# A change to a kernel

A Trainium2 kernel in raw Bass. Each change is traced through the code before it is run; then its result is given, and at the end why.

## The inputs

From the reference program:

~~~python
D_MODEL = 1024
BATCH = 1
SEQ = 512
DEPTH = 2
GRID_W = 64
CTX_LEN = 256
N_MIXERS = 4
N_PER_TYPE = tuple(len(range(m, DEPTH, N_MIXERS)) for m in range(N_MIXERS))
NORM_EPS = 1e-6
CHUNK = 64
HG_DK = 128
HG_HEADS = D_MODEL // HG_DK
HG_DV = D_MODEL // HG_HEADS
HG_WIDTH = HG_HEADS * HG_DK
AT_HD = 64
AT_HEADS = D_MODEL // AT_HD
AT_KV_HEADS = AT_HEADS // 4
AT_GROUP = AT_HEADS // AT_KV_HEADS
AT_Q_DIM = AT_HEADS * AT_HD
AT_KV_DIM = AT_KV_HEADS * AT_HD
AT_QKV_DIM = AT_Q_DIM + 2 * AT_KV_DIM
AT_WINDOW = 128
AT_BLOCK = 128
ROPE_BASE = 10000.0
AXIS_DIM = AT_HD // 2
RT_DK = 256
RT_HEADS = D_MODEL // RT_DK
RT_DV = 2 * RT_DK
RT_QK_DIM = RT_HEADS * RT_DK
RT_V_DIM = RT_HEADS * RT_DV
RT_IN_DIM = 2 * RT_QK_DIM + 2 * RT_V_DIM
RW_HEAD = 64
RW_HEADS = D_MODEL // RW_HEAD
RW_DECAY_LORA = max(32, int(round(1.8 * D_MODEL ** 0.5 / 32)) * 32)
RW_AAA_LORA = max(32, int(round(1.8 * D_MODEL ** 0.5 / 32)) * 32)
RW_GN_EPS = 64e-5
D_FF = 2816
F32 = jnp.float32
~~~

The reference program's inputs, by name, type and shape:

~~~text
x: float32 [1, 512, 1024]
c: float32 [1, 1024]
ctx: float32 [1, 256, 1024]
c_ctx: float32 [1024]
ada_w: float32 [2, 1024, 6144]
ada_b: float32 [2, 6144]
norm1_g: float32 [2, 1024]
norm2_g: float32 [2, 1024]
ffn_w_up: float32 [2, 1024, 5632]
ffn_conv_w: float32 [2, 3, 3, 2816]
ffn_conv_b: float32 [2, 2816]
ffn_w_down: float32 [2, 2816, 1024]
hg_w_in: float32 [1, 1024, 5120]
hg_lb_logits: float32 [3, 1024]
hg_norm_g: float32 [1, 128]
hg_w_out: float32 [1, 1024, 1024]
at_w_qkv: float32 [1, 1024, 1536]
at_b_qkv: float32 [1, 1536]
at_sink: float32 [1, 16]
at_w_out: float32 [1, 1024, 1024]
rt_w_in: float32 [0, 1024, 6144]
rt_decay_exp: float32 [0, 2, 4]
rt_w_out: float32 [0, 2048, 1024]
rw_mix: float32 [0, 6, 1024]
rw_w_rkv: float32 [0, 3, 1024, 1024]
rw_w0: float32 [0, 2, 1024]
rw_w1: float32 [0, 2, 1024, 64]
rw_w2: float32 [0, 2, 64, 1024]
rw_a0: float32 [0, 2, 1024]
rw_a1: float32 [0, 2, 1024, 64]
rw_a2: float32 [0, 2, 64, 1024]
rw_g1: float32 [0, 1024, 160]
rw_g2: float32 [0, 160, 1024]
rw_k_k: float32 [0, 1024]
rw_k_a: float32 [0, 1024]
rw_r_k: float32 [0, 16, 64]
rw_ln_w: float32 [0, 1024]
rw_ln_b: float32 [0, 1024]
rw_w_out: float32 [0, 1024, 1024]
final_norm_g: float32 [1024]
~~~

## The kernel

This version passes the check below. Parts that the changes do not touch are left out, as marked.

~~~python
from contextlib import ExitStack
import concourse.bass as bass
from concourse import mybir
F32 = mybir.dt.float32
F32R = mybir.dt.float32r
BF16 = mybir.dt.bfloat16
U8 = mybir.dt.uint8
ALU = mybir.AluOpType
ACT = mybir.ActivationFunctionType
AX = mybir.AxisListType
P = 128
D = 1024
KC = D // P
CTX, LAT = 256, 512
TOK = CTX + LAT
NCH = TOK // P
CCH = CTX // P
FF = 2816
FC = FF // P
GROUPS = (8, 8, 6)
HEADS = 8
GRID_H, GRID_W = LAT // 64, 64
EPS = 1e-6
LEVELS = 7
AT_SCALE = 64 ** -0.5
FWD = list(range(NCH))
BWD = list(range(CCH - 1, -1, -1)) + list(range(NCH - 1, CCH - 1, -1))
assert sum(GROUPS) == FC
PC0, PL0, PE0 = 512 - CTX, 512, 512 + LAT
HG0, HG1 = 128, 128 + TOK
HG_HALVES = [(slice(HG0, 512), slice(0, 384)), (slice(512, HG1), slice(384, TOK))]
T_HG, T_HGO = 0, 5 * HEADS
T_FF0 = T_HGO + KC
FF_TILES = 2 * FC + len(GROUPS) * KC
T_AT = T_FF0 + FF_TILES
T_ATO = T_AT + 12
T_FF1 = T_ATO + KC
TILES = T_FF1 + FF_TILES
ADA_GROUPS = 24
ADA_FIRST = 4
NB = 3
AHEAD = 2
SH1, SC1, G1, SH2, SC2, G2 = range(6)
SMALL = {}
# ... lines 45 to 49 left out
NSMALL = _at
class Tally:
    def __init__(self, base=0):
        self.n = base
    def add(self, n=1):
        self.n += n
        return self
    def now(self, back=0):
        return self.n - back
    def some(self, back=0):
        return self.n - back > 0
    def times(self, m, plus):
        return m * self.n + plus
    def half(self, back=0, unit=1):
        return unit * ((self.n - back + 1) // 2)
def trunk(nc, small_in, x_in, ada_in, w_in, ident_in, masks_in, rope_in, rot_in, tri_in, out):
    ctx = ExitStack()
    with ctx:
        def sb(name, shape, dt=F32, scope=ctx):
            return scope.enter_context(nc.sbuf_tensor(name, shape, dt))
        def sem(name):
            return ctx.enter_context(nc.semaphore(name))
        X = sb("X", [P, KC, TOK])
        with ExitStack() as s:
            PT = [[sb(f"PT{i}{b}", [P, 4, 4, P], F32, s) for b in range(2)] for i in range(2)]
            PT5 = [sb(f"PT5{i}", [P, 4, 2, P], F32, s) for i in range(2)]
            PB = [sb(f"PB{i}", [P, 5 * P + 1], F32, s) for i in range(3)]
        HH = sb("HH", [P, KC, TOK], F32R)
        HL = sb("HL", [P, KC, TOK], F32R)
        Y = sb("Y", [P, KC, TOK])
        with ExitStack() as s:
            WR = [sb(f"WR{i}", [P, KC, P], F32, s) for i in range(NB)]
        WL = [sb(f"WL{i}", [P, KC, P], F32R) for i in range(NB)]
        WH = [sb(f"WH{i}", [P, KC, P], F32R) for i in range(NB)]
# ... lines 84 to 86 left out
        AR = [sb(f"ada_raw{i}", [P, 2, 512]) for i in range(4)]
# ... lines 88 to 90 left out
        sqrt_set = sb("sqrt_set", [P, 1])
        masks = sb("masks", [P, LEVELS + 1, P], U8)
        small = sb("small", [P, NSMALL])
        sig_c = sb("sig_c", [P, KC, 2])
# ... lines 95 to 104 left out
        def part(name):
            a, b = SMALL[name]
            return small[:, a:b]
# ... lines 108 to 117 left out
        with ExitStack() as s:
            FD = [sb(f"FD{i}", [P, 2, TOK], F32, s) for i in range(2)]
            KK = [sb(f"KK{i}", [P, 2, TOK], F32, s) for i in range(2)]
            QQ = [sb(f"QQ{i}", [P, 2, TOK], F32, s) for i in range(2)]
            Q = sb("Q", [P, TOK], F32, s)
            VT = sb("VT", [P, TOK], F32, s)
            V = sb("V", [P, TOK], F32, s)
            RF = sb("RF", [P, TOK], F32, s)
            RB = sb("RB", [P, TOK], F32, s)
            PS = sb("PS", [P, TOK], F32, s)
            SF = sb("SF", [P, NCH - 1, P], F32, s)
            SB = sb("SB", [P, NCH - 1, P], F32, s)
            KL = [sb(f"KL{i}", [P, TOK], F32, s) for i in range(2)]
        with ExitStack() as s:
            GH = sb("GH", [P, max(GROUPS), TOK], F32R, s)
            GL = sb("GL", [P, max(GROUPS), TOK], F32R, s)
            UW = (GRID_H + 2) * (GRID_W + 2)
            UP = [sb(f"UP{i}", [P, UW + CTX + 2], F32, s) for i in range(2)]
            ACC = [sb(f"ACC{i}", [P, TOK], F32, s) for i in range(2)]
            row2 = sb("row2", [P, 512], F32, s)
        with ExitStack() as s:
            KH = [sb(f"KH{i}", [P, TOK], F32R, s) for i in range(2)]
            KO = [sb(f"KO{i}", [P, TOK], F32R, s) for i in range(2)]
            QH = [sb(f"QH{i}", [P, 4, LAT], F32R, s) for i in range(2)]
            QO = [sb(f"QO{i}", [P, 4, LAT], F32R, s) for i in range(2)]
            AVT = sb("AVT", [P, TOK], F32, s)
            AV = [sb(f"AV{i}", [P, NCH, P], F32, s) for i in range(2)]
            KX = sb("KX", [P, CTX], F32, s)
            RAW = [sb(f"RAW{i}", [P, LAT], F32, s) for i in range(2)]
            ROT = sb("ROT", [P, LAT], F32, s)
# ... lines 148 to 155 left out
        SLOT = [ctx.enter_context(nc.psum_tensor(f"slot{i}", [P, 1024], F32)) for i in range(2)]
        MA = ctx.enter_context(nc.psum_tensor("MA", [P, 1024], F32))
        MB = ctx.enter_context(nc.psum_tensor("MB", [P, 1024], F32))
        LAT_SLOTS = [t[:, a:a + LAT] for t in (SLOT[0], SLOT[1], MA) for a in (0, 512)]
        NS = len(LAT_SLOTS)
        mask_stage = Y[:, 6:8, :].rearrange("p c t -> p (c t)")[:, 0:(LEVELS + 1) * P]
        SQ = [Y[:, 0, :], Y[:, 1, :]]
        SSQ = Y[:, 2, :]
        NT = [Y[:, 3, :], Y[:, 4, :]]
# ... lines 165 to 199 left out
        BACK, FORE = 0, 1
        def ada_row(n):
            return row0 if n < ADA_FIRST else RB if n < ADA_FIRST + HEADS else row2
        def of_level(t, at, tokens, s):
            whole = t[:, :, :]
            return bass.AP(whole.tensor, whole.offset + at, [list(whole.ap[0]), [2 * s, tokens // (2 * s)], [TOK + s, 2], [1, s]])
        def half(t, plane, s, which):
            return t[:, plane, :].rearrange("p (n two s) -> p n two s", two=2, s=s)[:, :, which, :]
        def total(t, plane, s, which):
            return half(t, plane, s, which)[:, :, 0:1]
        def spread_totals(t, plane, s, which):
            return total(t, plane, s, which).to_broadcast([P, TOK // (2 * s), s])
        def padded(u):
            return u[:, 0:UW].rearrange("p (h w) -> p h w", w=GRID_W + 2), u[:, UW:]
        def window(bi):
            first = max(bi - 1, 0)
            return first, min(bi + 1, LAT // P - 1) - first + 1
        UNITS = [(i, bi, r, half) for i in range(2) for bi in range(LAT // P) for r in range(4) for half in range(2)]
        PAIRS = len(UNITS) // 2
        BLOCKS = PAIRS // 4
        LEAD = 2
        NPB = len(PB)
        def chunks(u):
            return 2 + window(UNITS[u][1])[1]
        def fifths(u):
            return sum(1 for j in range(0, u, 4) if chunks(j) == 5)
        def spans(layer_tokens):
            lat = (slice(PL0, PE0), slice(CTX, TOK), 0)
            return [(slice(PC0, PL0), slice(0, CTX), 1), lat] if layer_tokens == TOK else [lat]
        def pieces_after():
            after, n, t = {}, 4 * ADA_FIRST, 5
# ... lines 231 to 245 left out
        PIECES = pieces_after()
# ... lines 247 to 258 left out
            def load_piece(n):
                i = n - 4 * ADA_FIRST
                if i >= 4:
                    sp.wait_ge(pair_used, i // 2 - 1)
                sp.dma_start(AR[i % 4][:, :, :], ada_in[n].rearrange("p (f o) -> p f o", f=2)).then_inc(piece_in[i % 4], 16)
# ... lines 264 to 282 left out
            def split_heads():
                pool.wait_ge(tile_done, T_HGO)
                for h in range(HEADS - 1):
                    pool.wait_ge(y_ready, h + 1)
                    pool.tensor_scalar(HH[:, h, :], Y[:, h, :], 1.0, 0.0, ALU.mult, ALU.add).then_inc(early_hi, 1)
                    pool.wait_ge(early_hi, h + 1)
                    pool.tensor_tensor(HL[:, h, :], Y[:, h, :], HH[:, h, :].bitcast(F32), ALU.subtract).then_inc(early_lo, 1)
            split_heads()
            def sink_columns():
                pool.wait_ge(nsink_ready, 1)
                for u in range(len(UNITS)):
                    i, bi, r, part = UNITS[u]
                    hd, n = i * 8 + part * 4 + r, chunks(u)
                    if u >= NPB:
                        pool.wait_ge(p_turned, u - NPB + 1)
                    pool.tensor_scalar(PB[u % NPB][:, n * P:n * P + 1], nsink[:, hd:hd + 1], 1.0, 0.0, ALU.mult, ALU.add).then_inc(sink_col, 1)
                    if u >= 3:
                        scaled_probs(u - 3)
                for u in range(len(UNITS) - 3, len(UNITS)):
                    scaled_probs(u)
            def scaled_probs(u):
                n = chunks(u) * P
                pool.wait_ge(rden_ready, u + 1)
                pool.tensor_scalar(PB[u % NPB][:, 0:n], PB[u % NPB][:, 0:n], rden[u % 4][:, :], 1.0, ALU.mult, ALU.mult).then_inc(probs_scaled, 1)
# ... lines 307 to 309 left out
        def _(pe):
            mm = nc.tensor.matmul
            turn = nc.tensor.transpose
            tile, rows, pieces, stats, sums, parts = Tally(), Tally(), Tally(), Tally(), Tally(), Tally()
            def chunk(c):
                return slice(PC0 + c * P, PC0 + (c + 1) * P)
            def begin_tile(s):
                assert tile.now() % 2 == s
                tile.add()
                pe.wait_ge(w_split, tile.now())
                if tile.some(2):
                    pe.wait_ge(evacuated[s], tile.half(2))
            def products(s, half, k, hi, lo, kn=KC, hg=False):
                po, to = HG_HALVES[half] if hg else spans(TOK)[half][:2]
                w = tile.now(1) if (tile.now(1)) % 2 == s else tile.now(2)
                mm(SLOT[s][:, po], WH[w % NB][:, k, :], hi[:, k, to], start=(k == 0), stop=False)
                mm(SLOT[s][:, po], WH[w % NB][:, k, :], lo[:, k, to], start=False, stop=False)
                last = mm(SLOT[s][:, po], WL[w % NB][:, k, :], hi[:, k, to], start=False, stop=(k == kn - 1))
                if half == 1 and k == kn - 1:
                    last.then_inc(tile_done, 1)
            def both_halves(s, k, hi, lo, kn=KC):
                w = tile.now(1) if (tile.now(1)) % 2 == s else tile.now(2)
                for part, (wt, x) in enumerate(((WH, hi), (WH, lo), (WL, hi))):
                    for po, to, _ in spans(TOK):
                        last = mm(SLOT[s][:, po], wt[w % NB][:, k, :], x[:, k, to], start=(k == 0 and part == 0), stop=(k == kn - 1 and part == 2))
                if k == kn - 1:
                    last.then_inc(tile_done, 1)
            def half_tile(s, half, hi, lo, kn=KC, hg=False):
                for k in range(kn):
                    products(s, half, k, hi, lo, kn, hg)
            def first_tiles(tokens, tokens1=None, hg=False):
                for s in range(2):
                    begin_tile(s)
                done = parts.now()
                parts.add(KC)
                for k in range(KC):
                    pe.wait_ge(lo_ready, done + k + 1)
                    for s in range(2):
                        for half in range(2) if (tokens, tokens1 or tokens)[s] == TOK else (1,):
                            products(s, half, k, HH, HL, hg=hg)
            def full_tile(s, tokens, hi, lo, kn=KC, hg=False):
                begin_tile(s)
                if tokens == TOK and not hg:
                    for k in range(kn):
                        both_halves(s, k, hi, lo, kn)
                    return
                if tokens == TOK:
                    half_tile(s, 0, hi, lo, kn, hg)
                half_tile(s, 1, hi, lo, kn, hg)
            def third_tile(tokens, hg=False):
                begin_tile(0)
                for k in range(KC):
                    if tokens == TOK and not hg:
                        both_halves(0, k, HH, HL)
                    else:
                        for half in range(2) if tokens == TOK else (1,):
                            products(0, half, k, HH, HL, hg=hg)
            def more_tiles(pairs, tokens, hi, lo, kn=KC):
                for _ in range(pairs):
                    full_tile(0, tokens, hi, lo, kn)
                    full_tile(1, tokens, hi, lo, kn)
            def ada_turn():
                pe.wait_ge(ada_copied, rows.now())
                if rows.some(1):
                    pe.wait_ge(ada_ready, rows.now(1))
                for m in range(4):
                    last = mm(MB[:, 512 + 2 * m:514 + 2 * m], ada_row(rows.now(1))[:, m * P:(m + 1) * P], fold[:, :], start=True, stop=True)
                last.then_inc(ada_turned, 1)
            def ada_products(src, k):
                for f in range(4):
                    c = 2 * k + f
                    last = mm(MB[32 * f:32 * f + 32, 0:512], silu_w[:, c, :], src(f), start=(k == 0), stop=(k == 2))
                return last
            def ada_pair(k):
                i = pieces.now()
                pieces.add(2)
                for j in range(i, i + 2):
                    pe.wait_ge(piece_in[j % 4], 16 * (j // 4 + 1))
                ada_products(lambda f: AR[(i + f // 2) % 4][:, f % 2, :], k).then_inc(pair_used, 1)
                if k == 2:
                    rows.add()
            def ada_tiles(trips, tokens, hi, lo, kn=KC):
                for _ in range(trips):
                    for j in range(4):
                        begin_tile(j % 2)
                        for k in range(kn):
                            both_halves(j % 2, k, hi, lo, kn)
                            if j % 2 and k == 3:
                                ada_pair(j - 1)
                    ada_turn()
            def token_sums(src, first, dst=MA):
                stats.add()
                for c in range(first, NCH):
                    last = mm(dst[:, c:c + 1], src[:, c * P:(c + 1) * P], ones[:, :], start=True, stop=True)
                last.then_inc(ss_ready, 1)
            def spread(first):
                pe.wait_ge(rstd_ready, stats.now())
                for c in range(first, NCH):
                    last = mm(MB[:, chunk(c)], rstd6[:, c:c + 1].to_broadcast([P, P]), ident[:, :], start=True, stop=True)
                last.then_inc(rstd_spread, 1)
            def keep_busy(n):
                for _ in range(n):
                    mm(MA[:, 512:768], ident[:, :], small[:, 0:256], start=True, stop=True)
            def norm_pe(first, more=True):
                sums.add(KC - 1)
                if more:
                    keep_busy(6)
                pe.wait_ge(sq_added, sums.now())
                pe.wait_ge(ada_ready, rows.now())
                token_sums(SSQ, first)
                if more:
                    keep_busy(1)
                spread(first)
                if more:
                    keep_busy(7)
            pe.wait_ge(silu_ready, 1)
            for g in range(ADA_FIRST):
                pe.wait_ge(ada0_in[g], 16 if g else 64)
                for k in (0, 2):
                    if g == 0:
                        last = ada_products(lambda f: AR[k + f // 2][:, f % 2, :], k)
                    else:
                        last = ada_products(lambda f: AD0[:, 4 * g - 4 + k + f // 2, f % 2, :], k)
                last.then_inc(ada0_used, 1)
                rows.add()
                if g == 0:
                    pe.wait_ge(fold_ready, 1)
                ada_turn()
                if g == ADA_FIRST - 2:
                    sums.add(KC - 1)
                    pe.wait_ge(sq_added, sums.now())
                    token_sums(SSQ, 0)
            pe.wait_ge(ada_ready, rows.now())
            spread(0)
            level, head, scored, mixed = Tally(), Tally(), Tally(), Tally()
            def level_scores(b, n):
                if n != 0:
                    level.add()
                    pe.wait_ge(level_ready, level.now())
                if n >= 0:
                    mixed.add()
                    pe.wait_ge(keys_mixed, mixed.now())
                if scored.some(0):
                    pe.wait_ge(scores_read, scored.now())
                scored.add()
                for c in range(NCH):
                    t = slice(c * P, (c + 1) * P)
                    if n < 0:
                        last = mm(MA[:, chunk(c)], KL[1][:, t], Q[:, t], start=True, stop=True)
                    else:
                        last = mm(MA[:, chunk(c)], KL[n % 2][:, t], of_level(QQ[b], c * P, P, 2 ** n), start=True, stop=True)
                last.then_inc(scores_done, 1)
            def value_turn(b):
                for c in range(NCH):
                    last = turn(MB[:, chunk(c)], VT[:, c * P:(c + 1) * P], ident[:, :])
                last.then_inc(v_turned, 1)
            def key_value(b):
                pe.wait_ge(kq_final, head.now())
                pe.wait_ge(ada_ready, rows.now())
                pe.wait_ge(v_ready, head.now())
                for plane, dst in ((0, MB), (1, MA)):
                    if dst is MA:
                        pe.wait_ge(scores_read, scored.now())
                    for c in range(NCH):
                        last = turn(dst[:, chunk(c)], KK[b][:, plane, c * P:(c + 1) * P], ident[:, :])
                    last.then_inc(k_turned, 1)
                for n, (kt, dst, order) in enumerate(((RF, MB, FWD), (RB, MA, BWD))):
                    pe.wait_ge(kt_ready, head.times(2, n - 1))
                    for c in order[:-1]:
                        t = slice(c * P, (c + 1) * P)
                        last = mm(dst[:, chunk(c)], kt[:, t], V[:, t], start=True, stop=True)
                    last.then_inc(kv_done, 1)
            def outputs(b):
                pe.wait_ge(states_ready, head.times(2, 0))
                for c in range(NCH):
                    t = slice(c * P, (c + 1) * P)
                    f, k = FWD.index(c), BWD.index(c)
                    last = mm(MB[:, chunk(c)], V[:, t], PS[:, t], start=True, stop=(f == 0 and k == 0))
                    if f > 0:
                        last = mm(MB[:, chunk(c)], SF[:, f - 1, :], QQ[b][:, FORE, t], start=False, stop=(k == 0))
                    if k > 0:
                        last = mm(MB[:, chunk(c)], SB[:, k - 1, :], QQ[b][:, BACK, t], start=False, stop=True)
                last.then_inc(o_done, 1)
            def head_sums():
                pe.wait_ge(o_squared, head.now())
                pe.wait_ge(o_evac, head.now())
                token_sums(RF, 0, MB)
            def head_spread():
                spread(0)
            def head_step(b, parity, tail=True, project=True):
                def between(n):
                    if tail and n == 0:
                        key_value(1 - b)
                    if tail and n == 1:
                        outputs(1 - b)
                    if n == 2:
# ... lines 506 to 525 left out
                for n in range(10):
                    if project:
                        s = (parity + n // 2) % 2
                        if n % 2 == 0:
                            begin_tile(s)
                        half_tile(s, n % 2, HH, HL, hg=True)
                    elif 2 <= n < HEADS + 1:
                        pe.wait_ge(early_lo, n - 1)
                        head_products(n - 2)
                    between(n)
            def head_products(k):
                for s in range(2):
                    for half in range(2):
                        products(s, half, k, HH, HL)
            first_tiles(TOK, hg=True)
            third_tile(TOK, hg=True)
            for j in range(3, 5):
                full_tile(j % 2, TOK, HH, HL, hg=True)
            head_step(0, 1, tail=False)
            for _ in range(3):
# ... lines 546 to 561 left out
            def feed_forward():
                gated.add(2)
                for g, n in enumerate(GROUPS):
# ... lines 565 to 577 left out
                    if g < 2:
                        ada_tiles(1, TOK, GH, GL, n)
                        more_tiles(1, TOK, GH, GL, n)
                    else:
                        more_tiles(KC // 2 - 1, TOK, GH, GL, n)
            norm_pe(0)
# ... lines 584 to 586 left out
            def value_turns(dst):
                for c in range(NCH):
                    last = turn(dst[:, chunk(c)], AVT[:, c * P:(c + 1) * P], ident[:, :])
                last.then_inc(v_turned, 1)
            def at_projections():
                first_tiles(TOK, LAT)
                third_tile(LAT)
                full_tile(1, LAT, HH, HL)
                full_tile(0, LAT, HH, HL)
                full_tile(1, TOK, HH, HL)
                full_tile(0, TOK, HH, HL)
                pe.wait_ge(evacuated[1], tile.half(1))
                value_turns(MB)
                for j in range(4):
                    full_tile((j + 1) % 2, LAT, HH, HL)
                full_tile(1, TOK, HH, HL)
            def at_scores_of(k):
# ... lines 604 to 607 left out
                first, n = window(bi)
                q = slice(bi * P, (bi + 1) * P)
                lat = slice(CTX + first * P, CTX + (first + n) * P)
                for po, to in ((slice(PC0, PL0), slice(0, CTX)), (slice(PL0, PL0 + n * P), lat)):
                    for e, (a, b) in enumerate(((QH, KH), (QH, KO), (QO, KH))):
                        for part, S in enumerate((MB, MA)):
                            hp = slice(64 * part, 64 * part + 64)
                            last = mm(S[:, po], a[i][hp, r, q], b[i][hp, to], start=(e == 0), stop=(e == 2))
                last.then_inc(at_scores, 2)
            def at_turn(u):
# ... lines 618 to 623 left out
                if chunks(u) == 5:
                    if u % 4 == 0 and fifths(u):
                        pe.wait_ge(last_ready, fifths(u))
                    at = (2 * (r % 2) + part) * P
                    last = turn(SLOT[1][:, at:at + P], PB[u % NPB][:, 4 * P:5 * P], ident[:, :])
                last.then_inc(p_turned, 1)
            def at_values(v, cs):
                i, bi, _, _ = UNITS[8 * v]
                first, n = window(bi)
                at = [0, 1] + [CCH + first + j for j in range(n)]
                if cs[0] == 0:
                    pe.wait_ge(pt_ready, 8 * v + 8)
# ... lines 636 to 639 left out
                for c in cs:
                    for part in range(2):
                        hp = slice(64 * part, 64 * part + 64)
                        probs = PT[v % 2][part][:, c, :, :] if c < 4 else PT5[v % 2][:, :, part, :]
                        last = mm(SLOT[1][hp, 512:1024], AV[i][:, at[c], hp], probs, start=(c == 0), stop=(c == n + 1))
                if cs[-1] == n + 1:
                    last.then_inc(pv_done, 1)
# ... lines 647 to 671 left out
            def lat_begin():
                tile.add()
                pe.wait_ge(w_split, tile.now())
                f = lat.now()
                lat.add()
                if f >= NS:
                    pe.wait_ge(slot_free[f % NS], f // NS)
                return f, tile.now(1)
            def lat_products(opened, k, kn, hi, lo):
                f, w = opened
                dst, t = LAT_SLOTS[f % NS], slice(CTX, TOK)
                mm(dst, WH[w % NB][:, k, :], hi[:, k, t], start=(k == 0), stop=False)
                mm(dst, WH[w % NB][:, k, :], lo[:, k, t], start=False, stop=False)
                last = mm(dst, WL[w % NB][:, k, :], hi[:, k, t], start=False, stop=(k == kn - 1))
                if k == kn - 1:
                    last.then_inc(tile_done, 1)
# ... lines 688 to 720 left out
        def _(act):
# ... lines 722 to 725 left out
            def split_high(last):
                while high.now() <= min(last, TILES - 1):
                    t = high.now()
                    act.wait_ge(w_in_done[t % NB], 16 * (t // NB + 1))
                    go(WH[t % NB][:, :, :], WR[t % NB][:, :, :], ACT.Copy).then_inc(w_hi_done, 1)
                    high.add()
            def next_tile():
                split_high(tile.now() + AHEAD)
                tile.add()
                act.wait_ge(tile_done, tile.now())
# ... lines 736 to 739 left out
            def skip_tiles(n):
                split_high(tile.now() + n - 1 + AHEAD)
                tile.add(n)
            def token_std(scale, first, src=MA):
                stats.add()
                act.wait_ge(ss_ready, stats.now())
                go(std6[:, first:NCH], src[:, first:NCH], ACT.Sqrt, bias=eps_t[:, :], scale=scale).then_inc(std_ready, 1)
            def square(c, t):
                if c >= 2:
                    act.wait_ge(sq_added, added.now() + max(1, c - 2))
                go(SQ[c % 2][:, t], X[:, c, t], ACT.Square).then_inc(sq_ready, 1)
            def norm_act(tokens, shift, tiles=None, early=False, ring=None):
                t = slice(TOK - tokens, TOK)
                for c in range(KC if tiles is not None else 0):
                    if c == 1:
                        go(sqrt_set[:, :], eps_t[:, :], ACT.Sqrt)
                    if tiles is not None:
                        split_high(tiles + c + AHEAD)
                        if ring is None:
                            act.wait_ge(evacuated[c % 2], tiles // 2 + c // 2 + 1)
                        else:
                            act.wait_ge(slot_free[(ring + c) % NS], (ring + c) // NS + 1)
                    square(c, t)
# ... lines 763 to 769 left out
                for c in range(KC):
# ... lines 771 to 773 left out
                    act.wait_ge(normed, norms.now())
                    for _, to, v in spans(tokens):
                        last = go(HH[:, c, to], NT[c % 2][:, to], ACT.Identity, bias=ada[:, shift + c, v:v + 1])
                    last.then_inc(hi_ready, 1)
            def ada_copy():
                rows.add()
                act.wait_ge(pair_used, rows.times(2, -2 * ADA_FIRST))
                go(ada_row(rows.now(1))[:, 0:512], MB[:, 0:512], ACT.Copy).then_inc(ada_copied, 1)
            rows = Tally(ADA_FIRST)
            def mixer_hi(tokens, first=0):
                t = slice(TOK - tokens, TOK)
                for c in range(first, KC):
                    go(HH[:, c, t], Y[:, c, t], ACT.Copy).then_inc(hi_ready, 1)
            head = Tally()
            def decays(b, plane, s):
                next_tile()
                go(FD[b][:, plane, :], SLOT[s][:, HG0:HG1], ACT.Sigmoid)
                go(KK[b][:, 1 - plane, :], SLOT[s][:, HG0:HG1], ACT.Sigmoid, scale=-1.0).then_inc(evacuated[s], 1)
            def query(s, h):
                next_tile()
                go(Q[:, :], SLOT[s][:, HG0:HG1], ACT.Copy, scale=oml[:, h:h + 1]).then_inc(evacuated[s], 1)
            mixes, scores = Tally(), Tally()
            def mix_keys(b, n):
                s = 2 ** n
                mixes.add()
                if n:
                    act.wait_ge(keys_ready, mixes.now(1))
                if n or scores.some():
                    act.wait_ge(scores_done, scores.times(LEVELS + 1, n))
                for plane in range(2):
                    k = KL[n % 2][:, :].rearrange("p (n two s) -> p n two s", two=2, s=s)[:, :, plane, :]
                    last = go(k, half(KK[b], plane, s, plane), ACT.Copy)
                last.then_inc(keys_mixed, 1)
            def values(s):
                next_tile()
                go(VT[:, :], SLOT[s][:, HG0:HG1], ACT.Copy).then_inc(evacuated[s], 1)
            def gate(s, h):
                next_tile()
                go(Y[:, h, :], SLOT[s][:, HG0:HG1], ACT.Sigmoid).then_inc(gate_sig, 1)
            def value_copy(b):
                act.wait_ge(v_turned, head.now())
                go(V[:, :], MB[:, PC0:PE0], ACT.Copy).then_inc(v_ready, 1)
            def key_copies():
                for n, (dst, src) in enumerate(((RF, MB), (RB, MA))):
                    act.wait_ge(k_turned, head.times(2, n - 1))
                    go(dst[:, :], src[:, PC0:PE0], ACT.Copy).then_inc(kt_ready, 1)
            def output_copies():
                act.wait_ge(o_done, head.now())
                go(RF[:, :], MB[:, PC0:PE0], ACT.Square).then_inc(o_squared, 1)
                go(V[:, :], MB[:, PC0:PE0], ACT.Copy, scale=hgn).then_inc(o_evac, 1)
            def head_step(b, parity, h, tail=True, project=True):
                s = parity
                mix_keys(b, 0)
# ... lines 827 to 856 left out
            for c in range(KC):
                square(c, slice(0, TOK))
            added.add(KC - 1)
            for g in range(ADA_FIRST):
# ... lines 861 to 864 left out
            split_high(1)
            norm_act(TOK, SH1 * KC, early=True)
            decays(0, FORE, 0)
            decays(0, BACK, 1)
# ... lines 869 to 882 left out
            def feed_forward(tokens):
                freed.add(2)
                def body(i, adds):
                    for b in range(2):
# ... lines 887 to 893 left out
                        if tokens == TOK:
                            go(cx[:, 1:1 + CTX], SLOT[0][:, PC0:PL0], ACT.Copy)
                        t0 = TOK - tokens
                        go(ACC[b][:, t0:TOK], SLOT[0][:, PE0 - tokens:PE0], ACT.Identity, scale=cw[b][:, 4:5], bias=cw[b][:, 9:10]).then_inc(evacuated[0], 1)
# ... lines 898 to 914 left out
            def lat_feed_forward():
# ... lines 916 to 932 left out
                def gate_chunk(i, b, back):
                    f = lat.now(1 + 2 * back)
                    act.wait_ge(conv_done, conv_n.now(back))
                    go(ACC[b][:, CTX:TOK], ACC[b][:, CTX:TOK], ACT.Gelu).then_inc(gelu_done, 1)
                    act.wait_ge(slot_free[f % NS], f // NS + 1)
                    go(GH[:, i, CTX:TOK], ACC[b][:, CTX:TOK], ACT.Copy).then_inc(g_hi, 1)
                for g, n in enumerate(GROUPS):
# ... lines 940 to 946 left out
                    if g < len(GROUPS) - 1:
                        skip_tiles(KC)
                    else:
                        tile.add(KC)
            conv_n, freed = Tally(), Tally()
# ... lines 952 to 955 left out
            def raw(s, j):
                if j % 6 > 0:
                    next_tile()
                n = j - j // 6
                if n >= 2:
                    act.wait_ge(roped, n - 1)
                go(RAW[n % 2][:, :], SLOT[s][:, PL0:PE0], ACT.Identity, bias=bqkv[:, j:j + 1]).then_inc(evacuated[s], 1)
            def rounded(i, j):
                act.wait_ge(rope_sum, 5 * i + j + 1)
                dst = KH[i][:, CTX:TOK] if j == 0 else QH[i][:, j - 1, :]
                go(dst, RAW[(5 * i + j) % 2][:, :], ACT.Copy).then_inc(rope_hi, 1)
            def value_copy_at(i, src):
                vals.add()
                act.wait_ge(v_turned, vals.now())
                go(AV[i][:, :, :], src[:, PC0:PE0].rearrange("p (c f) -> p c f", f=P), ACT.Copy).then_inc(v_ready, 1)
            def projected(i):
                next_tile()
                if i == 1:
                    act.wait_ge(roped, 1)
                go(KX[:, :], SLOT[0][:, PC0:PL0], ACT.Identity, bias=bqkv[:, i * 6:i * 6 + 1])
                raw(0, i * 6)
                if i == 1:
# ... lines 978 to 981 left out
                next_tile()
                go(AVT[:, :], SLOT[1][:, PC0:PE0], ACT.Identity, bias=bqkv[:, i * 6 + 5:i * 6 + 6]).then_inc(evacuated[1], 1)
                rounded(i, 4)
            def at_exp(u):
                n = chunks(u) * P + 1
                act.wait_ge(row_max, u + 1)
                act.wait_ge(sink_col, u + 1)
                go(PB[u % NPB][:, 0:n], PB[u % NPB][:, 0:n], ACT.Exp, scale=-1.0, bias=nmax[u % 4][:, :], accum_out=den[u % 4][:, :]).then_inc(probs_ready, 1)
            def at_copy(u):
                _, _, r, part = UNITS[u]
                v = u // 8
                act.wait_ge(p_turned, u + 1)
                if v >= 2 and u % 8 == 0:
                    act.wait_ge(pv_done, v - 1)
                go(PT[v % 2][part][:, :, r, :], SLOT[0][:, 512 * part:512 * part + 512].rearrange("p (c q) -> p c q", q=P), ACT.Copy).then_inc(pt_ready, 1)
                if chunks(u) == 5 and u % 4 == 3:
                    go(PT5[v % 2][:, r - 1:r + 1, :, :], SLOT[1][:, 0:512].rearrange("p (r h q) -> p r h q", r=2, h=2), ACT.Copy).then_inc(last_ready, 1)
            def attention():
                at_exp(0)
                at_exp(1)
                value_copy_at(1, SLOT[0])
                for u in range(2, 2 * LEAD):
                    at_exp(u)
                for k in range(PAIRS):
                    at_copy(2 * k)
                    at_copy(2 * k + 1)
                    for u in range(2 * k + 2 * LEAD, min(2 * k + 2 * LEAD + 2, len(UNITS))):
                        at_exp(u)
# ... lines 1010 to 1019 left out
        def _(dve):
# ... lines 1021 to 1024 left out
            def split_low(last):
                while low.now() <= min(last, TILES - 1):
                    t = low.now()
                    dve.wait_ge(w_hi_done, t + 1)
                    tt(WL[t % NB][:, :, :], WR[t % NB][:, :, :], WH[t % NB][:, :, :].bitcast(F32), ALU.subtract).then_inc(w_split, 1)
                    low.add()
            def mark(ins):
                steps.add()
                ins.then_inc(dve_step, 1)
            def settle():
                dve.wait_ge(dve_step, steps.now())
            def link(ins):
                mark(ins)
                settle()
# ... lines 1039 to 1057 left out
            def ada_add(j):
                dve.wait_ge(ada_turned, rows.now())
                tt(ada[:, j:j + 4, :], MB[:, 512:520].rearrange("p (m v) -> p m v", v=2),
                   ada_b[:, j:j + 4].unsqueeze(2).to_broadcast([P, 4, 2]), ALU.add).then_inc(ada_ready, 1)
            def add_square(c, tokens):
                t = slice(TOK - tokens, TOK)
                if c == 0:
                    return
                dve.wait_ge(sq_ready, squares.now() + c + 1)
                if c > 1:
                    dve.wait_ge(sq_added, added.now())
                added.add()
                tt(SSQ[:, t], SQ[0][:, t] if c == 1 else SSQ[:, t], SQ[c % 2][:, t], ALU.add).then_inc(sq_added, 1)
            def token_rstd(first):
                stats.add()
                dve.wait_ge(std_ready, stats.now())
                nc.vector.reciprocal(rstd6[:, first:NCH], std6[:, first:NCH]).then_inc(rstd_ready, 1)
# ... lines 1075 to 1085 left out
            def norm_dve(tokens, gain, scale, shift, early=False):
                t = slice(TOK - tokens, TOK)
                squares.add(KC)
                if scale is not None:
# ... lines 1090 to 1099 left out
                def scaled(c):
                    if c >= 2:
                        dve.wait_ge(lo_ready, lows + c - 1)
                    for po, to, v in spans(tokens):
                        last = stt(NT[c % 2][:, to], X[:, c, to], coef[:, c, v:v + 1], MB[:, po], ALU.mult, ALU.mult)
                    last.then_inc(normed, 1)
                def low(c):
                    his.add()
                    dve.wait_ge(hi_ready, his.now())
                    for _, to, v in spans(tokens):
                        last = stt(HL[:, c, to], NT[c % 2][:, to], ada[:, shift + c, v:v + 1], HH[:, c, to].bitcast(F32), ALU.add, ALU.subtract)
                    last.then_inc(lo_ready, 1)
                scaled(0)
# ... lines 1113 to 1120 left out
            def mixer_lo(tokens, first=0):
                t = slice(TOK - tokens, TOK)
                for c in range(first, KC):
                    his.add()
                    dve.wait_ge(hi_ready, his.now())
                    tt(HL[:, c, t], Y[:, c, t], HH[:, c, t].bitcast(F32), ALU.subtract).then_inc(lo_ready, 1)
            def residual(tokens, gate):
                for c in range(KC):
                    split_low(tile.now() + AHEAD)
                    tile.add()
                    dve.wait_ge(tile_done, tile.now())
                    for po, to, v in spans(tokens):
                        last = stt(X[:, c, to], SLOT[c % 2][:, po], ada[:, gate + c, v:v + 1], X[:, c, to], ALU.mult, ALU.add)
                    last.then_inc(evacuated[c % 2], 1)
            def last_residual(tokens, gate):
                for c in range(KC):
                    split_low(tile.now() + AHEAD)
                    tile.add()
                    dve.wait_ge(tile_done, tile.now())
                    for po, to, v in spans(tokens):
                        last = stt(X[:, c, to], SLOT[c % 2][:, po], ada[:, gate + c, v:v + 1], X[:, c, to], ALU.mult, ALU.add)
                    last.then_inc(evacuated[c % 2], 1)
                    if c > 0:
                        add_square(c - 1, tokens)
                add_square(KC - 1, tokens)
            head, level = Tally(), Tally()
            def forget(b, parity, h):
                tile.add(2)
                dve.wait_ge(evacuated[parity], tile.half())
                tile.add()
                dve.wait_ge(evacuated[1 - parity], tile.half())
                tile.add(2)
                f = FD[b][:, :, :].rearrange("p d t -> p (d t)")
                link(ts(f, f, oml[:, h:h + 1], lbv[:, h:h + 1], ALU.mult, ALU.add))
            def decayed_queries(b):
                mark(tt(QQ[b][:, :, :], Q[:, :].unsqueeze(1).to_broadcast([P, 2, TOK]), FD[b][:, :, :], ALU.mult))
            def diagonal(b):
                level.add()
                tt(KL[1][:, :], KK[b][:, 0, :], KK[b][:, 1, :], ALU.add).then_inc(level_ready, 1)
            def merge_keys(b, n):
                s = 2 ** n
                settle()
                mixed.add()
                dve.wait_ge(keys_mixed, mixed.now())
                k, f = KK[b], FD[b]
                tt(half(k, 0, s, 0), half(k, 0, s, 0), spread_totals(f, FORE, s, 1), ALU.mult)
                last = tt(half(k, 1, s, 1), half(k, 1, s, 1), spread_totals(f, BACK, s, 0), ALU.mult)
                last.then_inc(keys_ready, 1)
            mixed = Tally()
            def merge_queries(b, n, done):
                s = 2 ** n
                dve.wait_ge(scores_done, done)
                q, f = QQ[b], FD[b]
                tt(half(q, FORE, s, 1), half(q, FORE, s, 1), spread_totals(f, FORE, s, 0), ALU.mult)
                last = tt(half(q, BACK, s, 0), half(q, BACK, s, 0), spread_totals(f, BACK, s, 1), ALU.mult)
                if n < LEVELS - 1:
                    level.add()
                    last.then_inc(level_ready, 1)
                else:
                    last.then_inc(kq_final, 1)
            def merge_totals(b, n):
                if n < LEVELS - 1:
                    dve.wait_ge(level_ready, level.now())
                else:
                    dve.wait_ge(kq_final, head.now())
                s = 2 ** n
                for plane in (FORE, BACK):
                    mark(tt(total(FD[b], plane, s, 0), total(FD[b], plane, s, 0), total(FD[b], plane, s, 1), ALU.mult))
            taken = Tally()
            def take(n):
                taken.add()
                dve.wait_ge(scores_done, taken.now())
                if taken.some(1):
                    dve.wait_ge(scores_read, taken.now(1))
                for c in range(2):
                    t = slice(c * TOK // 2, (c + 1) * TOK // 2)
                    last = nc.vector.copy_predicated(
                        PS[:, t].rearrange("p (c t) -> p c t", t=P), masks[:, n:n + 1, :].to_broadcast([P, NCH // 2, P]),
                        MA[:, PC0 + t.start:PC0 + t.stop].rearrange("p (c t) -> p c t", t=P))
                last.then_inc(scores_read, 1)
            def states(b):
                settle()
                for n, (st, plane, src, order) in enumerate(((SF, FORE, MB, FWD), (SB, BACK, MA, BWD))):
                    dve.wait_ge(kv_done, head.times(2, n - 1))
                    for j, c in enumerate(order[:-1]):
                        kv = src[:, PC0 + c * P:PC0 + (c + 1) * P]
                        if j == 0:
                            ins = cp(st[:, 0, :], kv)
                        else:
                            ins = stt(st[:, j, :], st[:, j - 1, :], FD[b][:, plane, c * P:c * P + 1], kv, ALU.mult, ALU.add)
                        if j < NCH - 2:
                            link(ins)
                    ins.then_inc(states_ready, 1)
            def head_out(h):
                dve.wait_ge(rstd_spread, stats.now())
                link(tt(V[:, :], V[:, :], MB[:, PC0:PE0], ALU.mult))
                y = Y[:, h:h + 1, :].rearrange("p o t -> p (o t)")
                tt(y, y, V[:, :], ALU.mult).then_inc(y_ready, 1)
            def gate(s, h):
                dve.wait_ge(gate_sig, gates.add().now())
                y = Y[:, h:h + 1, :].rearrange("p o t -> p (o t)")
                tt(y, y, SLOT[s][:, HG0:HG1], ALU.mult).then_inc(evacuated[s], 1)
            gates = Tally()
            def head_step(b, parity, h, j0, tail=True, project=True):
                forget(b, parity, h)
                first = tile.now()
# ... lines 1227 to 1234 left out
                head.add()
                take(LEVELS)
                for n in range(LEVELS):
                    merge_keys(b, n)
                    if tail and n == 0:
# ... lines 1240 to 1243 left out
                    if project and n in (0, 2, 3, 4):
                        split_low(first + (3 if n == 0 else n + 2))
                rows.add()
                ada_add(j0)
                if project:
                    gate(parity, h + 1)
            norm_dve(TOK, norm_g[0][:, 0, :], SC1 * KC, SH1 * KC, early=True)
            dve.wait_ge(masks_in_done, 16)
            mark(cp(masks[:, :, :].rearrange("p n t -> p (n t)"), mask_stage))
# ... lines 1253 to 1268 left out
            def feed_forward(tokens):
# ... lines 1270 to 1274 left out
                def body(i, adds, col=None):
                    for b in range(2):
# ... lines 1277 to 1285 left out
                        for j, k in enumerate(taps):
# ... lines 1287 to 1293 left out
                            if j < len(taps) - 1:
                                link(ins)
                            else:
                                ins.then_inc(conv_done, 1)
                        tile.add()
# ... lines 1299 to 1325 left out
                def gate_mult(b, back):
                    f = lat.now(1 + 2 * back)
                    dve.wait_ge(gelu_done, conv_n.now(back))
                    dve.wait_ge(tile_done, tile.now(2 * back))
                    tt(ACC[b][:, CTX:TOK], ACC[b][:, CTX:TOK], LAT_SLOTS[f % NS], ALU.mult).then_inc(slot_free[f % NS], 1)
                def gate_low(i, b, back):
                    dve.wait_ge(g_hi, conv_n.now(back))
                    tt(GL[:, i, CTX:TOK], ACC[b][:, CTX:TOK], GH[:, i, CTX:TOK].bitcast(F32), ALU.subtract).then_inc(g_lo, 1)
# ... lines 1334 to 1393 left out
            SWAP = [(p + 16) % 32 for p in range(32)]
            def rope_sums(n):
                b = n % 2
                i, j = n // 5, n % 5
                dve.wait_ge(evacuated[j % 2], (T_AT + 6 * i + j) // 2 + 1)
                link(nc.vector.stream_shuffle(ROT[:, :], RAW[b][:, :], SWAP))
                mark(tt(RAW[b][:, :], RAW[b][:, :], rope[:, 0, :], ALU.mult))
                mark(tt(ROT[:, :], ROT[:, :], rope[:, 1, :], ALU.mult))
                settle()
                tt(RAW[b][:, :], RAW[b][:, :], ROT[:, :], ALU.add).then_inc(rope_sum, 1)
            def rope_low(n):
                i, j = n // 5, n % 5
                hi, lo = (KH[i][:, CTX:TOK], KO[i][:, CTX:TOK]) if j == 0 else (QH[i][:, j - 1, :], QO[i][:, j - 1, :])
                dve.wait_ge(rope_hi, n + 1)
                tt(lo, RAW[n % 2][:, :], hi.bitcast(F32), ALU.subtract).then_inc(roped, 1)
# ... lines 1409 to 1421 left out
            def edges(bi):
                at = 5 if bi == 0 else 0
                return edge[:, at * P:(at + 2 + window(bi)[1]) * P]
            def masked_max(u):
                i, bi, r, part = UNITS[u]
                hd, n = i * 8 + part * 4 + r, chunks(u)
                dve.wait_ge(at_scores, u + 1 + (u + 1) % 2)
                if u >= NPB:
                    dve.wait_ge(p_turned, u - NPB + 1)
                if u >= 4:
                    dve.wait_ge(probs_ready, u - 3)
                nc.vector.tensor_tensor_reduce(PB[u % NPB][:, 0:n * P], (MB, MA)[part][:, PC0:PC0 + n * P], edges(bi), -AT_SCALE,
                                               nsink[:, hd:hd + 1], ALU.add, ALU.min, nmax[u % 4][:, :]).then_inc(row_max, 1)
            def inverse_sum(u):
                dve.wait_ge(probs_ready, u + 1)
                if u >= 4:
                    dve.wait_ge(probs_scaled, u - 3)
                nc.vector.reciprocal(rden[u % 4][:, :], den[u % 4][:, :]).then_inc(rden_ready, 1)
            def at_evac(v):
                i, bi, _, _ = UNITS[8 * v]
                dve.wait_ge(pv_done, v + 1)
                cp(Y[:, i * 4:i * 4 + 4, CTX + bi * P:CTX + (bi + 1) * P], SLOT[1][:, 512:1024].rearrange("p (r q) -> p r q", q=P)).then_inc(at_out, 1)
# ... lines 1444 to 1464 left out
def kernel(**inputs):
# ... lines 1466 to 1471 left out
    def cols(v):
        return np.ascontiguousarray(v.reshape(-1, P).T)
    def tiles(w):
        k, n = w.shape
        if k < D:
            w = np.concatenate([w, np.zeros((D - k, n), w.dtype)])
        return w.reshape(KC, P, n // P, P).transpose(2, 1, 0, 3)
# ... lines 1479 to 1489 left out
    def feed(layer):
        up, down = a["ffn_w_up"][layer], a["ffn_w_down"][layer]
        u, v = tiles(up[:, :FF]), tiles(up[:, FF:])
        out, at = [], 0
        for n in GROUPS:
            for c in range(at, at + n):
                out += [u[c:c + 1], v[c:c + 1]]
            out.append(tiles(down[at * P:(at + n) * P]))
            at += n
        return out
# ... lines 1500 to 1527 left out
    rope = np.stack([np.tile(np.cos(ang).T, (2, 1)), np.tile(np.sin(ang).T, (2, 1))], axis=1).astype(f)
# ... lines 1529 to 1542 left out
    aps = [nc.dram_tensor(f"in_{n}", v.shape, mybir.dt.from_np(v.dtype), kind="ExternalInput").ap() for n, v in arrays.items()]
    out = nc.dram_tensor("out", (P, KC, LAT), F32, kind="ExternalOutput").ap()
# ... lines 1545 to 1549 left out
~~~

## The check

Each version is built for the chip and then run in the instruction-level simulator with its race detector on. The run must end, and the outputs must be finite and agree with the reference within bounds. A version can fail by a data race, a semaphore race, a deadlock, NaN or inf, wrong values, a read of memory that it has not written, or a refusal by the build. The simulator fills memory that was never written with NaN and refuses most reads of bytes that still belong to an earlier tile.

## Change 1, to the kernel above

~~~diff
--- before.py
+++ after.py
@@ -452,12 +452,19 @@
                 if scored.some(0):
                     pe.wait_ge(scores_read, scored.now())
                 scored.add()
+                keys = KL[1] if n < 0 else KL[n % 2]
+                w = P if scored.now() == 1 else 64
                 for c in range(NCH):
-                    t = slice(c * P, (c + 1) * P)
-                    if n < 0:
-                        last = mm(MA[:, chunk(c)], KL[1][:, t], Q[:, t], start=True, stop=True)
-                    else:
-                        last = mm(MA[:, chunk(c)], KL[n % 2][:, t], of_level(QQ[b], c * P, P, 2 ** n), start=True, stop=True)
+                    for j in range(P // w):
+                        i = 1 - j if n == LEVELS - 1 else j
+                        at, to = c * P + i * w, c * P + j * w
+                        if n < 0:
+                            queries = Q[:, at:at + w]
+                        elif n < LEVELS - 1:
+                            queries = of_level(QQ[b], at, w, 2 ** n)
+                        else:
+                            queries = QQ[b][:, i, at:at + w]
+                        last = mm(MA[j * w:(j + 1) * w, PC0 + at:PC0 + at + w], keys[:, to:to + w], queries, start=True, stop=True)
                 last.then_inc(scores_done, 1)
             def value_turn(b):
                 for c in range(NCH):
~~~

### Trace

1. The diff has one hunk, inside `level_scores` on the PE queue.
   - `keys` names `KL[1]` for the diagonal (n < 0), else `KL[n % 2]`.
   - `w` is 128 on the call where `scored.now() == 1`, else 64.
   - The loop over 6 chunks gains an inner loop over `P // w` blocks with `i`, `at`, `to`.
   - The query operand takes three forms: `Q`, `of_level` with `w` tokens, or a plane of `QQ[b]`.
   - The output becomes `MA[j * w:(j + 1) * w, PC0 + at:PC0 + at + w]`, in MA's two banks.
   - No wait or increment changes. `last.then_inc(scores_done, 1)` stays after the loops.

2. Which call gets w = 128? `scored.add()` precedes the test, so it is the first call of the kernel. The callers in `between` and `head_step` are left out in part. The printed DVE order is `take(LEVELS)`, then n = 0..6, and each `take` waits for one more `scores_done`. The first call is therefore the diagonal, n = -1. There `P // w` is 1, j = 0, i = 0 and `at = to = c * P`, so the output is `MA[0:128, 256 + 128c : 384 + 128c]` with keys `KL[1]` and queries `Q`. That is exactly the old instruction.

3. First trip with w = 64, n = 0, c = 0. For j = 0: keys 0:64, queries `of_level(QQ[b], 0, 64, 1)`, output `MA[0:64, 256:320]`. For j = 1: keys 64:128, queries from 64, output `MA[64:128, 320:384]`. The query pattern is `[2,32],[769,2],[1,1]`, 64 elements, matching the 64 output columns. Relative to the base `at`, even tokens come from plane 0 and odd ones from plane 1. Since `at` is a multiple of 64, the alternation keeps its phase, so the same products are formed as before within the two diagonal 64-blocks.

4. Middle and edge trip, n = 5, s = 32, c = 5, j = 1: `at` = 704, pattern `[64,1],[800,2],[1,32]`. The last element is 704 + 800 + 31 = 1535, the last of the 2 × 768 elements in `QQ[b]`'s row. Nothing leaves the tensor.

5. Last level, n = 6. For j = 0, i = 1: `at` = 128c + 64, `to` = 128c, so keys of the first half meet queries of the second half, output rows 0:64, columns `PC0 + 128c + 64` on. For j = 1, i = 0: keys of the second half meet queries of the first.
   Is the plane right? The old pattern was `[128,1],[832,2],[1,64]`: the first 64 tokens from plane 0, the next 64 from plane 1 at offset 64. The new `QQ[b][:, i, at:at + w]` takes plane 0 for the first half and plane 1 for the second, already offset by i * 64 through `at`. The two agree. Largest end: 640 + 64 + 64 = 768, inside the plane.

6. Are the dropped blocks needed? Level n pairs keys and queries in opposite halves of a 2s-block, as `mix_keys` and `merge_queries` split them with `two=2, s=s`. For n ≤ 5 the 2s-block is at most 64 wide and lies in a diagonal 64-block. For n = 6 the pairs lie only in the off-diagonal blocks. The diagonal call needs only equal positions. The filling of `masks` is left out. The printed `take` copies from MA only where mask n is set; a level's mask selecting its own pairs asks for nothing outside the blocks written. Even a mask also covering pairs of later levels would have those overwritten by the later `take`, ending with n = 6.

7. `take` still reads all of `MA[:, 256:1024]`, half of which this call did not write. Is any of it unwritten memory? The first call filled all 128 partitions of all six chunks. Afterwards `key_value` writes full-height chunks into MA, and the scores overwrite blocks. Every byte therefore holds an earlier finite product or transpose in the same tensor MA, and the predicate discards it. The restriction of w = 64 to later calls closes the NaN question.

8. Do the written bits spoil this? The Trainium skill on PSUM states that `first_mm` clears bits, not data, over the bank and the quadrants written. Every score matmul is a complete group with `start=True, stop=True`, so nothing accumulates across another's clear. Blocks j = 0 and j = 1 cover quadrants 0-1 and 2-3. No open group in MA is printed around these calls: `outputs` accumulates in MB, and projections in SLOT. Data of neighbouring blocks remains readable.

9. Is the operand form legal? Keys are [128, 64] fp32 stationary, queries have 64 columns, and the output starts at partition 0 or 64. The Trainium skill on TensorE gives 0/32/64/96 as the start positions, with the column tile following the output start. Both operands begin at partition 0 with K = 128, so all blocks use one row tile; the PSUM page's warning concerns different row tiles in one bank, which does not arise. Each output stays in one bank: 256 + 128c + 64 boundaries never straddle 512.

10. Is completion covered by one increment? `last` is the j = 1 block of c = 5. The TensorE page says matmuls start and complete in program order, including concurrent tiles, so `scores_done` also covers the j = 0 blocks, and earlier full-height writes to the stale blocks.

11. Are writes ordered after reads? `pe.wait_ge(scores_read, scored.now())` remains ahead of `scored.add()`. The new writes are a subset of the old MA bytes, and the operand reads are subsets of the old `KL`, `Q` and `QQ` reads, behind the same `level_ready` and `keys_mixed` waits. KL's reuse by `mix_keys` and the query update in `merge_queries` both wait on `scores_done`, whose count stays one per call. No new race or cycle follows.

12. Weighing: no fault found. The riskiest new access is the `copy_predicated` read of MA blocks the current call left alone. It is closed by `w = P if scored.now() == 1 else 64`, which fills them once, and by the predicate on `masks[:, n:n + 1, :]`. The plane choice at n = 6 matches the old pattern element for element. The remaining uncertainty is the unseen mask contents. The forecast is a pass.

Verdict before the run: it passes the check (chance of passing: 90 in 100).

### Result

The version passed the check. It also gave the right result on a Trainium2 chip.

## Why change 1 passed

A near version read memory that it had not written, or went out of bounds:

~~~text
RuntimeError: Attempt to read data for psum tensor MA (id: 3) accessed memory that's partially uninitialized
~~~

From that version to this one:

~~~diff
--- before.py
+++ after.py
@@ -454,16 +454,16 @@
                 scored.add()
                 keys = KL[1] if n < 0 else KL[n % 2]
-                w = 64 if n == 6 else 32
+                w = P if scored.now() == 1 else 64
                 for c in range(NCH):
                     for j in range(P // w):
-                        i = j ^ 1 if n >= 5 else j
-                        at = c * P + i * w
+                        i = 1 - j if n == LEVELS - 1 else j
+                        at, to = c * P + i * w, c * P + j * w
                         if n < 0:
                             queries = Q[:, at:at + w]
-                        elif n < 5:
+                        elif n < LEVELS - 1:
                             queries = of_level(QQ[b], at, w, 2 ** n)
                         else:
-                            queries = QQ[b][:, i % 2, at:at + w]
-                        last = mm(MA[j * w:(j + 1) * w, PC0 + at:PC0 + at + w], keys[:, c * P + j * w:c * P + (j + 1) * w], queries, start=True, stop=True)
+                            queries = QQ[b][:, i, at:at + w]
+                        last = mm(MA[j * w:(j + 1) * w, PC0 + at:PC0 + at + w], keys[:, to:to + w], queries, start=True, stop=True)
                 last.then_inc(scores_done, 1)
             def value_turn(b):
~~~

The easiest place to break is `take`. Its `copy_predicated` takes `MA[:, PC0 + t.start:PC0 + t.stop]` over two halves, so all 128 partitions and 768 columns, while a call with w = 64 writes only two 64 × 64 blocks of each 128 × 128 chunk, half of it. The predicate from `masks` drops the other half, but the operand is still read.

The line that keeps this right is `w = P if scored.now() == 1 else 64`. The first call, the diagonal, has one block per chunk and fills all six chunks. Later calls leave finite, older scores or `key_value` results in the blocks they skip.

The near version had `w = 64 if n == 6 else 32`, so its first call wrote four 32 × 32 blocks per chunk, a quarter. The message names a read of `MA` that is "partially uninitialized"; likely the first `take`, since the message does not name the instruction. The rule, that a masked read still counts as a read of every byte, comes from that message.

The rest keeps the old products: levels 0 to 5 pair inside 64-blocks, and at level 6 `QQ[b][:, i, at:at + w]` matches the old step of TOK + 64 = 832. Starts 0 and 64 are legal column tiles by the TensorE page.

The trace in hindsight. The forecast was right. Step 7 decided it: it found the full-width read, named the unwritten half and closed it with the first full-height call. Steps 4 and 5 recount correctly: 704 + 800 + 31 = 1535, and 640 + 64 + 64 = 768. Step 2 rested partly on left-out lines of `between` and `head_step` for the call order, and step 6 on the left-out filling of `masks`. The pass agrees with both but does not prove the call order, since a first call at one of the levels 0 to 5 with w = 128 would form the old products too; the right result on the chip settles the column-tile writes of step 9 there.

To carry over. When matmuls are narrowed to the blocks that a mask keeps, check that the masked reader's whole PSUM operand has been written at least once before its first read; the predicate does not shrink the read.
